# A change to a kernel

A Trainium2 kernel in Tile. Each change is traced through the code before it is run; then its result is given, and at the end why.

## The inputs

From the reference program:

~~~python
D_MODEL = 1024
BATCH = 1
SEQ = 256
DEPTH = 2
CHUNK = 128
N_SGU_GROUPS = 8
SGU_WIDTH = D_MODEL
SGU_GROUP = SGU_WIDTH // N_SGU_GROUPS
DIFF_HEAD_DIM = 64
N_DIFF_HEADS = D_MODEL // (2 * DIFF_HEAD_DIM)
DIFF_QK_WIDTH = N_DIFF_HEADS * 2 * DIFF_HEAD_DIM
DIFF_V_WIDTH = N_DIFF_HEADS * 2 * DIFF_HEAD_DIM
Q_BLOCK = 128
ROPE_THETA = 10000.0
N_BRANCH = 2
IN_WIDTH = 2 * SGU_WIDTH + 2 * DIFF_QK_WIDTH + DIFF_V_WIDTH + N_BRANCH * D_MODEL
SPLITS = [SGU_WIDTH, 2 * SGU_WIDTH, 2 * SGU_WIDTH + DIFF_QK_WIDTH,
          2 * SGU_WIDTH + 2 * DIFF_QK_WIDTH,
          2 * SGU_WIDTH + 2 * DIFF_QK_WIDTH + DIFF_V_WIDTH]
D_FF = 2816
ALPHA = (2.0 * DEPTH) ** 0.25
BETA = (8.0 * DEPTH) ** -0.25
LN_EPS = 1e-5
kernel_name = "hybrid_sgu_diffattn_macaron_deepnorm"
_drawn_inputs = setup_inputs
def setup_inputs(seed: int = 0) -> dict:
    key = jax.random.key(seed)
    ks = jax.random.split(key, 20)
    f32 = jnp.float32
    nrm = lambda k, shape, s: jax.random.normal(k, shape, f32) * s
    x = jax.random.normal(ks[0], (BATCH, SEQ, D_MODEL), f32)
    w_in = nrm(ks[1], (DEPTH, D_MODEL, IN_WIDTH), D_MODEL ** -0.5)
    gate_b = nrm(ks[2], (DEPTH, N_BRANCH, D_MODEL), 0.02)
    sgu_ln_g = 1.0 + nrm(ks[3], (DEPTH, SGU_WIDTH), 0.02)
    sgu_ln_b = nrm(ks[4], (DEPTH, SGU_WIDTH), 0.02)
    sgu_w = nrm(ks[5], (DEPTH, N_SGU_GROUPS, CHUNK, CHUNK), CHUNK ** -0.5)
    sgu_b = 1.0 + nrm(ks[6], (DEPTH, N_SGU_GROUPS, CHUNK), 0.02)
    lam = nrm(ks[7], (DEPTH, 4, DIFF_HEAD_DIM), 0.1)
    diff_ln_g = 1.0 + nrm(ks[8], (DEPTH, 2 * DIFF_HEAD_DIM), 0.02)
    w_branch = jnp.concatenate([
        nrm(ks[9], (DEPTH, 1, SGU_WIDTH, D_MODEL), BETA * SGU_WIDTH ** -0.5),
        nrm(ks[10], (DEPTH, 1, DIFF_V_WIDTH, D_MODEL), BETA * DIFF_V_WIDTH ** -0.5)], axis=1)
    w_out = nrm(ks[11], (DEPTH, D_MODEL, D_MODEL), BETA * D_MODEL ** -0.5)
    ffn_w1 = nrm(ks[12], (DEPTH, 2, D_MODEL, D_FF), D_MODEL ** -0.5)
    ffn_w3 = nrm(ks[13], (DEPTH, 2, D_MODEL, D_FF), D_MODEL ** -0.5)
    ffn_w2 = nrm(ks[14], (DEPTH, 2, D_FF, D_MODEL), BETA * D_FF ** -0.5)
    ln_g = 1.0 + nrm(ks[15], (DEPTH, 3, D_MODEL), 0.02)
    ln_b = nrm(ks[16], (DEPTH, 3, D_MODEL), 0.02)
    return {"x": x, "w_in": w_in, "gate_b": gate_b, "sgu_ln_g": sgu_ln_g,
            "sgu_ln_b": sgu_ln_b, "sgu_w": sgu_w, "sgu_b": sgu_b, "lam": lam,
            "diff_ln_g": diff_ln_g, "w_branch": w_branch, "w_out": w_out,
            "ffn_w1": ffn_w1, "ffn_w3": ffn_w3, "ffn_w2": ffn_w2,
            "ln_g": ln_g, "ln_b": ln_b}
def setup_inputs(seed=0):
    import zlib
    import numpy as np
    out = dict(_drawn_inputs(seed))
    spreads = {}
    factors = {'gate_b': 8.0,
     'sgu_ln_g': 161.768,
     'sgu_ln_b': 161.522,
     'sgu_b': 96.049,
     'lam': 3.78,
     'diff_ln_g': 33.259}
    for name, (base, spread) in spreads.items():
        noise = np.random.default_rng([zlib.crc32(name.encode()), seed]).standard_normal(out[name].shape)
        drawn = base * np.exp(spread * noise) if base else spread * noise
        out[name] = __import__('jax').numpy.asarray(drawn.astype(out[name].dtype))
    for name, factor in factors.items():
        out[name] = (out[name] * factor).astype(out[name].dtype)
    return out
~~~

## The kernel

This version passes the check below.

~~~python
import math
from contextlib import ExitStack, contextmanager, nullcontext
import numpy as np
import concourse.bass as bass
import concourse.tile as tile
from concourse import mybir
from concourse._compat import with_exitstack
from concourse.masks import make_causal_mask, make_identity
F32 = mybir.dt.float32
F32R = mybir.dt.float32r
BF16 = mybir.dt.bfloat16
I32 = mybir.dt.int32
U16 = mybir.dt.uint16
AF = mybir.ActivationFunctionType
ALU = mybir.AluOpType
AX = mybir.AxisListType
P = 128
D = 1024
T = 256
NT = T // P
KT = D // P
DEPTH = 2
DFF = 2816
FT = DFF // P
FB = 4
HEADS = 8
HD = 64
GROUPS = 8
ALPHA = (2.0 * DEPTH) ** 0.25
EPS = 1e-5
CH = 2048
HC = CH // 2
NEG = -1e30
ROPE_THETA = 10000.0
STEP = 1000
WARM = 37
BIG = 3e38
RAW, HL = 4, 8
RSQRT_START = -554050368.0
def lambda_init(layer):
    return 0.8 - 0.6 * math.exp(-0.3 * layer)
@with_exitstack
def trunk(ctx, tc, x, xT, w13a, w13b, w2, wb, wqk, wa, wbr, wo, gateb, sgug, sgub, sguwT, sgubias, lam, diffg,
          lng, lnb, lngT, lnbT, cosT, sinT, out):
    nc = tc.nc
    V, A, G, PE = nc.vector, nc.scalar, nc.gpsimd, nc.tensor
    ctx.enter_context(tc.manual_schedule(engines={mybir.EngineType.PE}))
    const = ctx.enter_context(tc.tile_pool(name="const", bufs=1))
    raw_pool = ctx.enter_context(tc.tile_pool(name="raw", bufs=RAW))
    hi_pool = ctx.enter_context(tc.tile_pool(name="hi", bufs=HL))
    lo_pool = ctx.enter_context(tc.tile_pool(name="lo", bufs=HL))
    xs = ctx.enter_context(tc.tile_pool(name="xs", bufs=2))
    act = ctx.enter_context(tc.tile_pool(name="act", bufs=27))
    res = ctx.enter_context(tc.tile_pool(name="res", bufs=2))
    tmp = ctx.enter_context(tc.tile_pool(name="tmp", bufs=2))
    small = ctx.enter_context(tc.tile_pool(name="small", bufs=3))
    psum = ctx.enter_context(tc.tile_pool(name="psum", bufs=4, space=bass.MemoryType.PSUM))
    serial = [0]
    def name(s):
        serial[0] += 1
        return f"{s}_{serial[0]}"
    def bank():
        return psum.tile([P, 512], F32, tag="main", name=name("bank"))
    def side_bank():
        return psum.tile([P, 512], F32, tag="side", name=name("sbank"))
    def slots(s, n, dtype=F32):
        return [act.tile([P, 512], dtype, tag="slot", name=name(s)) for _ in range((n + 1) // 2)]
    def view(tiles, per=2):
        return lambda k: tiles[k // per][:, (k % per) * T : (k % per + 1) * T]
    def both(k):
        return x_cat[k // 4][:, k % 4]
    def parts(f):
        return (lambda k: f(k)[:, :T]), (lambda k: f(k)[:, T:])
    def t512(s, n=2):
        return tmp.tile([P, 512], F32, tag="main", name=name(s), bufs=n)
    def s512(s, n=4):
        return tmp.tile([P, 512], F32, tag="side", name=name(s), bufs=n)
    def sm(s, n, dtype=F32, bufs=2):
        return small.tile([P, n], dtype, tag=f"{s}{n}", name=name(s), bufs=bufs)
    chunk = [0]
    def step():
        chunk[0] += 1
        tc.cur_priority = chunk[0] * STEP
    tc.cur_priority = 0
    @contextmanager
    def soon():
        was = tc.cur_priority
        tc.cur_priority = max(0, was - 2 * STEP)
        yield
        tc.cur_priority = was
    clock = [0.0]
    tasks = []
    def beat(w):
        clock[0] += w
        for task in list(tasks):
            if task[0] <= clock[0]:
                turn(task)
    def turn(task):
        try:
            task[0] = clock[0] + next(task[1])
        except StopIteration:
            tasks.remove(task)
    def beside(task, delay):
        tasks.append([clock[0] + delay, task])
    def finish_tasks():
        while tasks:
            for task in list(tasks):
                turn(task)
    latest, added, emptied, silu, turned_by, loaded, spread = [None, None], [None], [None], [None], [None], [None], [None]
    def behind(ins):
        return tc.issue_after(ins) if ins is not None else nullcontext()
    def stream(src, width=CH, sub=HC, lent=(), after=(None, None)):
        step()
        raw = raw_pool.tile([P, CH], F32, tag="raw", name=name("raw"))
        loaded[0] = nc.sync.dma_start(raw[:, :width], src).ins
        out = []
        for o in range(0, width, HC):
            if o // HC in lent:
                hi, lo = ([act.tile([P, 512], F32R, tag="slot", name=name(n)) for _ in range(2)] for n in ("lhi", "llo"))
                at = [(hi[j], lo[j]) for j in range(2)]
            else:
                hi = hi_pool.tile([P, HC], F32R, tag="hi", name=name("whi"))
                lo = lo_pool.tile([P, HC], F32R, tag="lo", name=name("wlo"))
                at = [(hi[:, p : p + sub], lo[:, p : p + sub]) for p in range(0, HC, sub)]
            for p, (h, w) in zip(range(0, HC, sub), at):
                r = raw[:, o + p : o + p + sub]
                with behind(latest[0]):
                    A.activation(h, r, AF.Copy)
                with behind(after[o // HC] or latest[1]):
                    V.tensor_tensor(out=w, in0=r, in1=h.bitcast(F32), op=ALU.subtract)
            out.append((hi, lo))
        return out
    def planes(v):
        return v.bitcast(U16).rearrange("p (w c) -> p w c", w=2)
    def numbers(v):
        return v.bitcast(U16).rearrange("p (c w) -> p w c", w=2)
    def parted(src, out):
        for w in range(2):
            G.tensor_copy(out=planes(out)[:, w], in_=numbers(src)[:, w])
    def moved(src, out):
        for w in range(2):
            nc.sync.dma_start(planes(out)[:, w].rearrange("p (k t) -> p k t", t=P), planes(src)[:, w], transpose=True)
    def joined(src, out, eng):
        for w in range(2):
            eng.tensor_copy(out=numbers(out)[:, w], in_=planes(src)[:, w])
    def transposed(src, out, via, first, second, eng):
        parted(src, out)
        yield first
        with behind(loaded[0]):
            moved(out, via)
        yield second
        with behind(added[0]) if eng is V else nullcontext():
            joined(via, out, eng)
    def split(hi, lo, src):
        a = A.activation(hi, src, AF.Copy)
        return a.ins, V.tensor_tensor(out=lo, in0=src, in1=hi.bitcast(F32), op=ALU.subtract).ins
    def rsqrt(v, eps):
        ve, y = sm("ve", 1), sm("yi", 1, I32)
        V.tensor_scalar(out=ve, in0=v, scalar1=eps, scalar2=None, op0=ALU.add)
        V.tensor_scalar(out=y, in0=ve.bitcast(I32), scalar1=-0.5, scalar2=RSQRT_START, op0=ALU.mult, op1=ALU.add)
        y = y.bitcast(F32)
        for e in (-26 / 27, -8 / 9, -2 / 3):
            a, z = sm("nwa", 1), sm("nwy", 1)
            V.tensor_scalar(out=a, in0=y, scalar1=y, scalar2=ve, op0=ALU.mult, op1=ALU.mult)
            V.tensor_scalar(out=z, in0=a, scalar1=3.0 * 2.0 ** e, scalar2=y, op0=ALU.subtract, op1=ALU.mult)
            y = z
        return y
    def rsqrt4(v, scale):
        ve, y = sm("ve", 4), sm("yi", 4, I32)
        G.tensor_scalar(out=ve, in0=v, scalar1=scale, scalar2=None, op0=ALU.mult)
        G.tensor_scalar(out=y, in0=ve.bitcast(I32), scalar1=-0.5, scalar2=RSQRT_START, op0=ALU.mult, op1=ALU.add)
        y = y.bitcast(F32)
        for e in (-26 / 27, -8 / 9, -2 / 3):
            a, z = sm("nwa", 4), sm("nwy", 4)
            G.tensor_tensor(out=a, in0=y, in1=y, op=ALU.mult)
            G.tensor_tensor(out=a, in0=a, in1=ve, op=ALU.mult)
            G.tensor_scalar(out=a, in0=a, scalar1=3.0 * 2.0 ** e, scalar2=None, op0=ALU.subtract)
            G.tensor_tensor(out=z, in0=a, in1=y, op=ALU.mult)
            y = z
        return y
    def three(ps, xh, xl, w_hi, w_lo, start, stop):
        for n, (w, xx) in enumerate([(w_hi, xh), (w_lo, xh), (w_hi, xl)]):
            PE.matmul(ps, xx, w, start=start and n == 0, stop=stop and n == 2)
    def gemm_a2(srcs, xc, zs, rs=lambda: s512("r"), scale=1.0):
        b, got = [], []
        for src in srcs:
            got += stream(src)
            for hi, _ in got[-2:]:
                b.append(bank())
                for k in range(KT):
                    PE.matmul(b[-1], hi[:, k * P : (k + 1) * P], xc(k), start=k == 0, stop=False)
                beat(0.65)
        for n, (_, lo) in enumerate(got):
            s = slice(n % 2 * T, (n % 2 + 1) * T)
            if n % 2 == 0:
                r, z = rs(), zs(n // 2)
            for k in range(KT):
                PE.matmul(b[n][:, :T], lo[:, k * P : (k + 1) * P], xc(k)[:, :T], start=False, stop=k == KT - 1)
            emptied[0] = A.activation(r[:, s], b[n][:, T:], AF.Copy, scale=scale).ins
            if scale == 1.0:
                a = V.tensor_tensor(out=z[:, s], in0=b[n][:, :T], in1=r[:, s], op=ALU.add)
            else:
                a = V.scalar_tensor_tensor(out=z[:, s], in0=b[n][:, :T], scalar=scale, in1=r[:, s], op0=ALU.mult,
                                           op1=ALU.add)
            added[0] = a.ins
            beat(0.35)
            if n % 2:
                yield n // 2, z
    def rows_b(ps, t, k0, piece, xh, xl, kts, c0=0, n=512):
        hi, lo = piece
        for j in range(2):
            k, o = k0 + j, j * 512 + c0
            wh, wl = (w[j][:, c0 : c0 + n] if isinstance(w, list) else w[:, o : o + n] for w in (hi, lo))
            three(ps[:, :n], xh(k)[:, t * P : (t + 1) * P], xl(k)[:, t * P : (t + 1) * P], wh, wl,
                  k == 0, k == kts - 1)
        beat(n / 1024)
    def gemm_b(src, kts, xh, xl, done, tail=4, last=()):
        blocks = [[(bank(), c, n) for c, n in (last if t else ()) or ((0, 512),)] for t in range(NT)]
        held = []
        for c in range(0, kts, 4):
            nk = min(4, kts - c)
            for i, piece in enumerate(stream(src[:, c * 512 : (c + nk) * 512], nk * 512)):
                k = c + 2 * i
                if k >= kts - tail:
                    held.append((k, piece))
                    continue
                for t in range(NT):
                    for ps, o, n in blocks[t]:
                        rows_b(ps, t, k, piece, xh, xl, kts, o, n)
        for t in range(NT):
            for ps, o, n in blocks[t]:
                for k, piece in held:
                    rows_b(ps, t, k, piece, xh, xl, kts, o, n)
                done(t, ps[:, :n], o, n)
    def gemm_b2(srcs, xh, xl, done, norm=None):
        lent, after = [()] * 4, [(None, None)] * 4
        if norm:
            lent = [(0, 1), (0,), (), ()]
            after[1:3] = (None, norm.ends[0]), (norm.ends[0], norm.ends[0])
        ps = [[bank() for _ in range(2)] for _ in range(NT)]
        got = [[None] * 4 for _ in range(2)]
        for t in range(NT):
            for c in range(2):
                if norm:
                    norm.ready(t, c)
                    after[3] = [norm.xlo.get((0, 1))] * 2
                for m in range(2):
                    n = 2 * c + m
                    if t == 0:
                        got[m][2 * c : 2 * c + 2] = stream(srcs[m][:, c * CH : (c + 1) * CH], sub=512, lent=lent[n],
                                                           after=after[n])
                    for i in range(2 * c, 2 * c + 2):
                        rows_b(ps[t][m], t, 2 * i, got[m][i], xh, xl, KT)
            with behind(latest[0] if t == 0 else None):
                done(t, ps[t])
    def gemm_first(srcs, done):
        step()
        ps = [[bank() for _ in range(2)] for _ in range(NT)]
        raw = [[raw_pool.tile([P, CH], F32, tag="raw", name=name("raw")) for _ in range(2)] for _ in range(2)]
        for k0, nk in ((0, 1), (1, 1), (2, 1), (3, 1), (4, 2), (6, 2)):
            xr = slots("xraw", 2)[0][:, : nk * T]
            nc.sync.dma_start(xr, xT[:, k0 * T : (k0 + nk) * T])
            c, k = k0 // 4, k0 % 4
            if nk == 2 or k % 2 == 0:
                w = [[p.tile([P, HC], F32R, tag=n, name=name("w" + n)) for p, n in ((hi_pool, "hi"), (lo_pool, "lo"))]
                     for _ in range(2)]
            for m in range(2):
                (A if k0 + m == 0 else nc.sync).dma_start(raw[c][m][:, k * 512 : (k + nk) * 512],
                                                          srcs[m][:, k0 * 512 : (k0 + nk) * 512])
            x = x_cat[c][:, k : k + nk]
            split(x[:, :, :T], x[:, :, T:], xr.rearrange("p (k t) -> p k t", k=nk))
            ws = [[[v[:, (k + j) % 2 * 512 : (k + j) % 2 * 512 + 512] for v in w[m]] for m in range(2)]
                  for j in range(nk)]
            for j in range(nk):
                for m in range(2):
                    split(*ws[j][m], raw[c][m][:, (k + j) * 512 : (k + j + 1) * 512])
            end = k0 + nk == KT
            for ts in ((0,), (1,)) if end else ((0, 1),):
                for j in range(nk):
                    for m in range(2):
                        hi, lo = ws[j][m]
                        for y, o in ((hi, 0), (hi, T), (lo, 0)):
                            for t in ts:
                                PE.matmul(ps[t][m], x[:, j, o + t * P : o + (t + 1) * P], y,
                                          start=k0 + j == 0 and o == 0 and y is hi,
                                          stop=k0 + j == KT - 1 and y is lo)
                        beat(0.25 * len(ts))
                if end:
                    done(ts[0], ps[ts[0]])
    warm = const.tile([P, P], BF16, name="warm")
    V.memset(warm, 0.0)
    A.activation(sm("first", 1), warm[:, :1], AF.Silu)
    b = side_bank()
    for _ in range(WARM):
        PE.matmul(b[:, :P], warm, warm, start=True, stop=True)
    x_cat = [xs.tile([P, 4, 512], F32R, tag="x", name=name("x")) for _ in range(2)]
    ident = const.tile([P, P], F32, name="ident")
    make_identity(nc, ident)
    mask = const.tile([P, T], F32, name="mask")
    cos_t = const.tile([P, T], F32, name="cos_t")
    sin_t = const.tile([P, T], F32, name="sin_t")
    dgs = const.tile([P, DEPTH], F32, name="dgs")
    gbh = const.tile([P, DEPTH, 2, KT], F32, name="gbh")
    ln_g, ln_b = (const.tile([P, DEPTH, 3, KT], F32, name=n) for n in ("ln_g", "ln_b"))
    neg_lam = []
    x_tok = [res.tile([P, D], F32, tag="y", name=name("xtok")) for _ in range(NT)]
    def setup(after):
        G.memset(mask[:, :P], 0.0)
        make_causal_mask(nc, mask[:, P:], NEG)
        lam_t = s512("lam").rearrange("p (l f d) -> p l f d", l=DEPTH, f=4)
        for dst, src in ((x_tok[0], x[:P, :]), (x_tok[1], x[P:, :]), (cos_t, cosT), (sin_t, sinT), (dgs, diffg),
                         (gbh, gateb), (ln_g, lngT), (ln_b, lnbT), (lam_t, lam.partition_broadcast(P))):
            first = dst
            while len(first.shape) > 2:
                first = first[:, 0]
            V.tensor_copy(first[:, :1], after)
            G.dma_start(dst, src)
        yield 12
        with behind(added[0]):
            V.tensor_scalar(out=gbh, in0=gbh, scalar1=0.5, scalar2=None, op0=ALU.mult)
        pr = s512("lampr").rearrange("p (l f d) -> p l f d", l=DEPTH, f=4)[:, :, :2]
        for j in range(2):
            with behind(added[0]):
                V.tensor_tensor(out=pr[:, :, j], in0=lam_t[:, :, 2 * j], in1=lam_t[:, :, 2 * j + 1], op=ALU.mult)
        ls = const.tile([P, DEPTH, 2], F32, name="ls")
        V.tensor_reduce(out=ls, in_=pr, op=ALU.add, axis=AX.X)
        A.activation(ls, ls, AF.Exp)
        for l in range(DEPTH):
            nl = const.tile([P, 1], F32, name=f"neg_lam{l}")
            V.tensor_scalar(out=nl, in0=ls[:, l, 1:2], scalar1=ls[:, l, 0:1], scalar2=-lambda_init(l),
                            op0=ALU.subtract, op1=ALU.add)
            neg_lam.append(nl)
            with behind(added[0]):
                V.tensor_scalar(out=dgs[:, l : l + 1], in0=dgs[:, l : l + 1], scalar1=1.0 - lambda_init(l),
                                scalar2=None, op0=ALU.mult)
    def bc_load(src, after):
        t = res.tile([P, D], F32, tag="bc", name=name("bc"), bufs=2)
        V.tensor_copy(t[:, :1], after)
        spread[0] = G.dma_start(t, src.partition_broadcast(P)).ins
        return t
    class Norm:
        def __init__(self, l, i, scale, eps, after, last=False):
            self.scale, self.eps, self.last, self.done = scale, eps, last, set()
            self.ends, self.xlo = [None] * NT, {}
            self.gT, self.bT = (v[:, l, i] for v in (ln_g, ln_b))
            self.y = x_tok
            self.group = 256 if last else 512
            self.st = [sm("st", D // self.group * 6, bufs=2) for _ in range(NT)]
            self.g, self.b = bc_load(lng[l, i], after), bc_load(lnb[l, i], after)
            if last:
                A.activation(self.g, self.g, AF.Copy, scale=-0.5)
                self.minus = s512("minus")
                A.activation(self.minus[:, :P], ident, AF.Copy, scale=-1.0)
                self.eps_t = self.minus[:, 2 * P : 2 * P + 1]
                V.memset(self.eps_t, eps)
                with behind(silu[0]):
                    A.activation(sm("first", 1), mask[:, :1], AF.Sqrt)
            else:
                self.x = [xs.tile([P, 4, 512], F32R, tag="x", name=name("x")) for _ in range(2)]
        def part(self, t, c, ps):
            s = slice(c, c + ps.shape[1])
            with behind(self.xlo.get((0, 0))):
                V.scalar_tensor_tensor(out=self.y[t][:, s], in0=self.y[t][:, s], scalar=self.scale, in1=ps,
                                       op0=ALU.mult, op1=ALU.add)
            for o in range(s.start, s.stop, self.group):
                g = o // self.group * 6
                V.bn_stats(out=self.st[t][:, g : g + 6], in_=self.y[t][:, o : o + self.group])
            if self.last and t == NT - 1 and s.stop < D:
                V.tensor_tensor(out=self.y[t][:, s], in0=self.y[t][:, s], in1=self.g[:, s], op=ALU.mult)
        def finish(self, t, waits):
            y = self.y[t]
            mv = sm("mv", 2)
            V.bn_aggr(out=mv, in_=self.st[t])
            if not self.last:
                r = rsqrt(mv[:, 1:2], self.eps)
                for s in (slice(0, 512), slice(512, D)):
                    self.ends[t] = V.tensor_scalar(out=y[:, s], in0=y[:, s], scalar1=mv[:, 0:1], scalar2=r,
                                                   op0=ALU.subtract, op1=ALU.mult).ins
                beside(self.turned(t, waits), 0)
                return
            cuts = [slice(*c) for c in ((768, D), (512, 768), (0, 512))]
            ve, sd, r, a = (sm(n, 1) for n in ("ve", "nwy", "nwa", "nwy"))
            G.tensor_scalar(out=ve, in0=mv[:, 1:2], scalar1=self.eps, scalar2=None, op0=ALU.add)
            A.activation(sd, mv[:, 1:2], AF.Sqrt, bias=self.eps_t)
            rows = [y[:, s] for s in cuts]
            if t == NT - 1:
                rows[1:] = [side_bank()[:, : s.stop - s.start] for s in cuts[1:]]
                for b, s in zip(rows[1:], cuts[1:]):
                    PE.matmul(b, ident, y[:, s], start=True, stop=False)
                diag = self.minus[:, P : 2 * P]
                A.activation(diag, self.minus[:, :P], AF.Copy, scale=mv[:, 0:1])
                for b, s in zip(rows[1:], cuts[1:]):
                    PE.matmul(b, diag, self.g[:, s], start=False, stop=True)
            for s in cuts[: 1 if t == NT - 1 else 3]:
                V.scalar_tensor_tensor(out=y[:, s], in0=y[:, s], scalar=mv[:, 0:1], in1=self.g[:, s],
                                       op0=ALU.subtract, op1=ALU.mult)
            V.reciprocal(out=r, in_=sd)
            V.tensor_scalar(out=a, in0=r, scalar1=r, scalar2=ve, op0=ALU.mult, op1=ALU.mult)
            V.tensor_scalar(out=r, in0=a, scalar1=3.0, scalar2=r, op0=ALU.subtract, op1=ALU.mult)
            for n, (s, v) in enumerate(zip(cuts, rows)):
                V.scalar_tensor_tensor(out=y[:, s], in0=v, scalar=r, in1=self.b[:, s], op0=ALU.mult, op1=ALU.add)
                (nc.sync, A)[n % 2].dma_start(out[t * P : (t + 1) * P, s], y[:, s])
        def turned(self, t, waits):
            for h in range(2):
                yield waits[h]
                self.turn(t, h)
            yield 8
            with behind(self.xlo[1, 1]):
                for v, op in ((self.g, ALU.mult), (self.b, ALU.add)):
                    V.tensor_tensor(out=self.y[t], in0=self.y[t], in1=v, op=op)
        def ready(self, t, h):
            assert (t, h) in self.done, (t, h)
        def turn(self, t, h):
            self.done.add((t, h))
            b = side_bank()
            for k in range(4):
                PE.transpose(b[:, k * P : (k + 1) * P], self.y[t][:, h * 512 + k * P : h * 512 + (k + 1) * P], ident)
            xf = s512("xf")
            hi, lo = (self.x[h][:, :, o + t * P : o + (t + 1) * P] for o in (0, T))
            with soon():
                for k in range(4):
                    s, f = slice(k * P, (k + 1) * P), slice(h * 4 + k, h * 4 + k + 1)
                    A.activation(xf[:, s], b[:, s], AF.Identity, scale=self.gT[:, f], bias=self.bT[:, f])
                with behind((None, self.ends[1])[h] if t == 0 else None):
                    last = split(hi, lo, xf.rearrange("p (k t) -> p k t", k=4))
            self.xlo[t, h] = last[1]
            if (t, h) == (1, 1):
                latest[:] = last
        def close(self):
            nonlocal x_cat
            if not self.last:
                x_cat = self.x
            return self
    def ffn(l, f, i, norm, last=False):
        xh, xl = parts(both)
        h_hi = [act.tile([P, 512], F32R, tag="slot", name=name("hhi")) for _ in range(FT // 2)]
        h_lo = [act.tile([P, 512], F32R, tag="slot", name=name("hlo")) for _ in range(FT // 2)]
        hh, hl = view(h_hi), view(h_lo)
        def front(t, ps):
            p = act.tile([P, 2, 512], F32, tag="val", name=name("planes"), bufs=2)
            s = p[:, 1]
            A.activation(s, ps[0], AF.Silu)
            V.tensor_tensor(out=s, in0=s, in1=ps[1], op=ALU.mult)
            beside(turned(t, s, p), 0)
        def turned(t, s, p):
            yield from transposed(s, p[:, 0], p[:, 1], 17, 6, G)
            x = p[:, 0].rearrange("p (k t) -> p k t", k=4)
            yield 6
            for j in range(2):
                hi, lo = (v[j].rearrange("p (k t) -> p k t", k=2)[:, :, t * P : (t + 1) * P] for v in (h_hi, h_lo))
                f = x[:, 2 * j : 2 * j + 2]
                with behind(silu[0]):
                    A.activation(hi, f, AF.Copy)
                with behind(added[0]):
                    V.tensor_tensor(out=lo, in0=f, in1=hi.bitcast(F32), op=ALU.subtract)
        if norm is None:
            gemm_first([w13b[l, f, 0], w13b[l, f, 1]], front)
        else:
            gemm_b2([w13b[l, f, 0], w13b[l, f, 1]], xh, xl, front, norm=norm)
        for j in range(FB, FT, 2):
            for m, z in gemm_a2([w13a[l, f, j - FB + m] for m in range(2)], both, lambda m: t512("silu")):
                s = z[:, :T]
                silu[0] = A.activation(s, s, AF.Silu).ins
                V.tensor_tensor(out=s, in0=s, in1=z[:, T:], op=ALU.mult)
                split(hh(j + m), hl(j + m), s)
                if norm is None and j + m == FB:
                    beside(setup(s[:, :1]), 0)
        ln = Norm(l, i, 2.0 * ALPHA, 4.0 * EPS, s[:, :1], last)
        gemm_b(w2[l, f, 0], FT, hh, hl, lambda t, p, c, n: ln.part(t, 0, p))
        def done(t, p, c, n):
            ln.part(t, 512 + c, p)
            if c + n == 512:
                ln.finish(t, ((2, 1.5), (2, 1))[t])
        gemm_b(w2[l, f, 1], FT, hh, hl, done, tail=14, last=((0, 256), (256, 256)) if last else ())
        return ln.close()
    def mixer(l, i, norm):
        xh, xl = parts(both)
        V_, VAL_ = 0, 1
        U_, GA_, GB_ = 0, 1, 2
        val = [act.tile([P, 2, 512], F32, tag="val", name=name("val"), bufs=2) for _ in range(NT)]
        def got_val(t, ps):
            for h in range(2):
                A.activation(val[t][:, h], ps[h], AF.Copy)
        gemm_b2([wb[l, VAL_, 0], wb[l, VAL_, 1]], xh, xl, got_val, norm=norm)
        hb = slots("hb", 2 * KT, F32R)
        def rope(src, scale, last=False):
            (_, z), = gemm_a2([src], both, lambda m: slots("z", 2)[0], lambda: t512("r"), scale)
            sw, r = t512("swap"), slots("qk", 2)[0]
            for q in range(4):
                o, i = q * 32, (q ^ 1) * 32
                nc.sync.dma_start(sw[o : o + 32, :], z[i : i + 32, :])
            r3, z3, s3 = (v.rearrange("p (j t) -> p j t", j=2) for v in (r, z, sw))
            c, s = (v.unsqueeze(1).to_broadcast([P, 2, T]) for v in (cos_t, sin_t))
            V.tensor_tensor(out=r3, in0=z3, in1=c, op=ALU.mult)
            turned_by[0] = G.tensor_tensor(out=s3, in0=s3, in1=s, op=ALU.mult).ins
            def rest():
                with behind(None if last else added[0]):
                    V.tensor_tensor(out=r, in0=r, in1=sw, op=ALU.add)
                yield 0
            beside(rest(), 1.25 if last else 1.55)
            return r
        def attend(hp, qT, kT):
            mx, sums = sm("mx", 8), sm("sums", 8)
            c4 = sm("c", 4)
            rc = sm("rc", 4)
            def rows(z, m, j, o, n):
                return z[m * HD : (m + 1) * HD, j * T + o : j * T + o + n]
            def scores(t):
                nk = (t + 1) * P
                banks = [side_bank() for _ in range(2)]
                for j in range(2):
                    for m in range(2):
                        PE.matmul(banks[m][:, j * nk : (j + 1) * nk], rows(qT, m, j, t * P, P), rows(kT, m, j, 0, nk),
                                  start=True, stop=True)
                return banks
            def exps(t, banks):
                nk = (t + 1) * P
                pp = []
                for m in range(2):
                    o = m * 4 + t * 2
                    p = s512("pp", 4)[:, : 2 * nk]
                    for j in range(2):
                        s, a = slice(j * nk, (j + 1) * nk), slice(o + j, o + j + 1)
                        V.tensor_tensor_reduce(out=p[:, s], in0=banks[m][:, s], in1=mask[:, T - nk :], scale=-1.0,
                                               scalar=BIG, op0=ALU.add, op1=ALU.min, accum_out=mx[:, a])
                        A.activation(p[:, s], p[:, s], AF.Exp, bias=mx[:, a], scale=-1.0, accum_out=sums[:, a])
                    pp.append(p)
                return pp
            def less(t, pp, out):
                nk = (t + 1) * P
                for j in range(2):
                    s = slice(j * nk, (j + 1) * nk)
                    V.scalar_tensor_tensor(out=out[:, s], in0=pp[1][:, s], scalar=c4[:, t * 2 + j : t * 2 + j + 1],
                                            in1=pp[0][:, s], op0=ALU.mult, op1=ALU.add)
                return out
            banks = [scores(t) for t in (1, 0)]
            second, first = exps(1, banks[0]), exps(0, banks[1])
            V.reciprocal(out=rc, in_=sums[:, 4:])
            V.scalar_tensor_tensor(out=c4, in0=rc, scalar=neg_lam[l], in1=sums[:, :4], op0=ALU.mult, op1=ALU.mult)
            d1, d0, aT1 = (slots(n, 2)[0] for n in ("d", "d", "aT"))
            d0, aT0 = d0[:, :T], d0[:, T:]
            less(1, second, d1)
            less(0, first, d0)
            yield 2.9
            with behind(turned_by[0]):
                for d, a in ((d1, aT1), (d0, aT0)):
                    parted(d, a)
            yield 1.6
            for d, a in ((d1, aT1), (d0, aT0)):
                moved(a, d)
            yield 3.3
            with behind(emptied[0]):
                for d, a in ((d1, aT1), (d0, aT0)):
                    for w in range(2):
                        A.activation(numbers(a)[:, w], planes(d)[:, w], AF.Copy)
            yield 0.9
            b = side_bank()
            for j in range(2):
                h = hp * 2 + j
                v = [val[c][:, h // 4, (h % 4) * P : (h % 4 + 1) * P] for c in range(2)]
                PE.matmul(b[:, j * P : (j + 1) * P], aT0[:, j * P : (j + 1) * P], v[0], start=True, stop=True)
                for c in range(2):
                    PE.matmul(b[:, T + j * P : T + (j + 1) * P], aT1[:, (j * 2 + c) * P : (j * 2 + c + 1) * P],
                               v[c], start=c == 0, stop=c == 1)
            on = slots("on", 2)[0]
            A.activation(on, b, AF.Copy)
            ss, s2 = sm("ss", 4), sm("s2", 4)
            A.activation(s2, sums[:, :4], AF.Square, scale=(2 * HD * EPS) ** 0.5)
            for q in range(4):
                s = slice(q * P, (q + 1) * P)
                A.activation(b[:, s], b[:, s], AF.Square, accum_out=ss[:, q : q + 1])
            yield 2
            with behind(turned_by[0]):
                G.tensor_tensor(out=ss, in0=s2, in1=ss, op=ALU.add)
            r = rsqrt4(ss, 1.0 / (2 * HD))
            yield 2.6
            for q in range(4):
                s = slice(q * P, (q + 1) * P)
                with behind(emptied[0]):
                    A.activation(on[:, s], on[:, s], AF.Copy, scale=r[:, q : q + 1])
            yield 1
            onT = slots("onT", 2)[0]
            yield from transposed(on, onT, on, 10, 0.3, V)
            yield 0.3
            dl = dgs[:, l : l + 1]
            for j in range(2):
                hi, lo = (hb[hp * 2 + j][:, o : o + T].rearrange("p (t c) -> p t c", t=NT) for o in (0, T))
                f = onT.rearrange("p (t j c) -> p j t c", t=NT, j=2)[:, j]
                with behind(emptied[0]):
                    A.activation(hi, f, AF.Copy, scale=dl)
                with behind(added[0]):
                    V.scalar_tensor_tensor(out=lo, in0=f, scalar=dl, in1=hi.bitcast(F32), op0=ALU.mult,
                                            op1=ALU.subtract)
        for hp in range(HEADS // 2):
            qT = rope(wqk[l, hp, 0], HD ** -0.5)
            kT = rope(wqk[l, hp, 1], 1.0, hp == HEADS // 2 - 1)
            beside(attend(hp, qT, kT), 4.5)
        gates = []
        for br, sec in ((0, GA_), (1, GB_)):
            gt = slots("gate", KT)
            gates.append(gt)
            for c in range(KT // 2):
                (_, b), = gemm_a2([wa[l, sec, c]], both, lambda m: t512("gz"), lambda: t512("r"))
                for n in range(2):
                    s = slice(n * T, (n + 1) * T)
                    A.activation(gt[c][:, s], b[:, s], AF.Tanh, scale=0.5,
                                 bias=gbh[:, l, br, c * 2 + n : c * 2 + n + 1])
        g_bc, b_bc = (bc_load(v[l], gates[0][0][:, :1]) for v in (sgug, sgub))
        vg = [act.tile([P, 2, 512], F32, tag="val", name=name("vg"), bufs=2) for _ in range(NT)]
        vst = [sm("vst", 12, bufs=2) for _ in range(NT)]
        for h in range(2):
            def got_v(t, ps, c, n):
                A.activation(vg[t][:, h], ps, AF.Gelu)
                V.bn_stats(out=vst[t][:, h * 6 : h * 6 + 6], in_=vg[t][:, h])
            gemm_b(wb[l, V_, h], KT, xh, xl, got_v)
        for t in range(NT):
            mv = sm("mv", 2)
            V.bn_aggr(out=mv, in_=vst[t])
            r = rsqrt(mv[:, 1:2], EPS)
            for h in range(2):
                s = slice(h * 512, h * 512 + 512)
                V.scalar_tensor_tensor(out=vg[t][:, h], in0=vg[t][:, h], scalar=mv[:, 0:1], in1=g_bc[:, s],
                                        op0=ALU.subtract, op1=ALU.mult)
                V.scalar_tensor_tensor(out=vg[t][:, h], in0=vg[t][:, h], scalar=r, in1=b_bc[:, s],
                                        op0=ALU.mult, op1=ALU.add)
        wsT, bsb = slots("wsT", 4), slots("bsb", 4)
        for h in range(2):
            s = slice(h * 512, h * 512 + 512)
            with behind(spread[0]):
                G.dma_start(wsT[h], sguwT[l][:, s])
            G.affine_select(out=wsT[h], in_=wsT[h], compare_op=ALU.is_ge, fill=0.0, base=0,
                            pattern=[[0, GROUPS // 2], [1, P]], channel_multiplier=-1)
            G.dma_start(bsb[h], sgubias[l][s].partition_broadcast(P))
        ha = slots("ha", 2 * KT, F32R)
        def spatial(gp, uu):
            b = side_bank()
            for j in range(2):
                g = gp * 2 + j
                s = slice((g % 4) * P, (g % 4 + 1) * P)
                for t in range(NT):
                    PE.matmul(b[:, j * T + t * P : j * T + (t + 1) * P], vg[t][:, g // 4, s], wsT[g // 4][:, s],
                               start=True, stop=True)
            s1 = s512("sgu", 4)
            bias = bsb[gp // 2][:, (gp % 2) * T : (gp % 2 + 1) * T].rearrange("p (j t) -> p j t", j=2)
            for t in range(NT):
                V.tensor_tensor(out=s1.rearrange("p (j n t) -> p j n t", j=2, n=2)[:, :, t],
                                 in0=b.rearrange("p (j n t) -> p j n t", j=2, n=2)[:, :, t], in1=bias, op=ALU.add)
            V.tensor_tensor(out=s1, in0=s1, in1=uu, op=ALU.mult)
            for j in range(2):
                h = ha[gp * 2 + j]
                split(h[:, :T], h[:, T:], s1[:, j * T : (j + 1) * T])
            yield 0
        for gp in range(GROUPS // 2):
            uu = slots("u", 2)[0]
            (_, uu), = gemm_a2([wa[l, U_, gp]], both, lambda m: uu)
            A.activation(uu, uu, AF.Gelu)
            beside(spatial(gp, uu), 3)
        def branch(br, h):
            for c in range(0, KT // 2, 2):
                for m, b in gemm_a2([wbr[l, br, c + m] for m in range(2)], lambda k: h[k], lambda m: t512("bz")):
                    g = gates[br][c + m]
                    V.scalar_tensor_tensor(out=g, in0=g, scalar=1.0, in1=b, op0=ALU.add, op1=ALU.mult)
                    yield c + m, g
        for _ in branch(1, hb):
            pass
        m_hi, m_lo = slots("mhi", KT, F32R), slots("mlo", KT, F32R)
        for c, m in branch(0, ha):
            V.tensor_tensor(out=m, in0=m, in1=gates[1][c], op=ALU.add)
            split(m_hi[c], m_lo[c], m)
        ln = Norm(l, i, 2.0 * ALPHA, 4.0 * EPS, m[:, :1])
        def done(t, ps):
            for h in range(2):
                ln.part(t, h * 512, ps[h])
            ln.finish(t, ((2, 1.5), (2, 1))[t])
        gemm_b2([wo[l, 0], wo[l, 1]], view(m_hi), view(m_lo), done)
        return ln.close()
    norm = None
    for l in range(DEPTH):
        norm = ffn(l, 0, 0, norm)
        norm = mixer(l, 1, norm)
        norm = ffn(l, 1, 2, norm, last=l == DEPTH - 1)
_INS = ["x", "xT", "w13a", "w13b", "w2", "wb", "wqk", "wa", "wbr", "wo", "gateb", "sgug", "sgub", "sguwT", "sgubias",
        "lam", "diffg", "lng", "lnb", "lngT", "lnbT", "cosT", "sinT"]
def _layout(i):
    c = np.ascontiguousarray
    L = DEPTH
    f = {k: np.asarray(v) for k, v in i.items()}
    x = f["x"].reshape(T, D)
    o = {"x": x, "xT": c(x.reshape(T, KT, P).transpose(2, 1, 0)).reshape(P, KT * T)}
    def cols(w):
        k, n = w.shape[-2:]
        w = w.reshape(*w.shape[:-2], k // P, P, n // P, P)
        a = w.ndim
        return w.transpose(*range(a - 4), a - 2, a - 3, a - 4, a - 1)
    def pairs(w):
        w = cols(w)
        lead = w.shape[:-4]
        n = w.shape[-4]
        w = w.reshape(*lead, n // 2, 2, P, KT, P)
        a = w.ndim
        return c(w.transpose(*range(a - 4), a - 3, a - 4, a - 2, a - 1)).reshape(*lead, n // 2, P, CH)
    def halves(w):
        k, n = w.shape[-2:]
        w = w.reshape(*w.shape[:-2], k // P, P, n // 512, 512)
        a = w.ndim
        w = c(w.transpose(*range(a - 4), a - 2, a - 3, a - 4, a - 1))
        return w.reshape(*w.shape[:-2], (k // P) * 512)
    nb = FB * P
    w1, w3 = f["ffn_w1"], f["ffn_w3"]
    o["w13a"] = c(np.stack([cols(w1[..., nb:]), cols(w3[..., nb:])], axis=4)).reshape(L, 2, FT - FB, P, CH)
    o["w13b"] = c(np.concatenate([halves(w1[..., :nb]), halves(w3[..., :nb])], axis=2))
    o["w2"] = halves(f["ffn_w2"])
    u, v, q, k, val, ga, gb = (f["w_in"][:, :, s * D : (s + 1) * D] for s in range(7))
    o["wb"] = np.stack([halves(w) for w in (v, val)], axis=1)
    o["wqk"] = np.stack([pairs(w) for w in (q, k)], axis=2)
    o["wa"] = np.stack([pairs(w) for w in (u, ga, gb)], axis=1)
    o["wbr"] = pairs(f["w_branch"])
    o["wo"] = halves(f["w_out"])
    o["gateb"] = c(f["gate_b"].reshape(L, 2, KT, P).transpose(3, 0, 1, 2))
    o["sgug"], o["sgub"] = f["sgu_ln_g"], f["sgu_ln_b"]
    o["sguwT"] = c(f["sgu_w"].transpose(0, 3, 1, 2)).reshape(L, P, GROUPS * P)
    o["sgubias"] = f["sgu_b"].reshape(L, GROUPS * P)
    o["lam"] = f["lam"]
    o["diffg"] = c(f["diff_ln_g"].T)
    o["lng"], o["lnb"] = f["ln_g"], f["ln_b"]
    for k in ("lng", "lnb"):
        o[k + "T"] = c(o[k].reshape(L, 3, KT, P).transpose(3, 0, 1, 2))
    inv = np.float32(ROPE_THETA) ** (-np.arange(0, HD, 2, dtype=np.float32) / np.float32(HD))
    ang = np.arange(T, dtype=np.float32)[:, None] * inv.astype(np.float32)[None, :]
    cs = np.cos(ang.astype(np.float64)).astype(np.float32).T
    sn = np.sin(ang.astype(np.float64)).astype(np.float32).T
    o["cosT"] = c(np.concatenate([cs, cs, cs, cs]))
    o["sinT"] = c(np.concatenate([-sn, sn, -sn, sn]))
    return o
def kernel(**inputs):
    import concourse.bacc as bacc
    from concourse.bass_utils import run_bass_kernel_spmd
    arrays = _layout(inputs)
    nc = bacc.Bacc("TRN2", target_bir_lowering=False, num_devices=1)
    feed, args = {}, []
    for n in _INS:
        a = np.ascontiguousarray(arrays[n])
        feed[f"in_{n}"] = a
        args.append(nc.dram_tensor(f"in_{n}", a.shape, mybir.dt.from_np(a.dtype), kind="ExternalInput").ap())
    out = nc.dram_tensor("out_x", (T, D), F32, kind="ExternalOutput").ap()
    with tile.TileContext(nc) as tc:
        trunk(tc, *args, out)
    r = run_bass_kernel_spmd(nc, [feed], core_ids=[0])
    return r.results[0]["out_x"].reshape(1, T, D)
~~~

## The check

Each version is built for the chip and then run in the instruction-level simulator with its race detector on. The run must end, and the outputs must be finite and agree with the reference within bounds. A version can fail by a data race, a semaphore race, a deadlock, NaN or inf, wrong values, a read of memory that it has not written, or a refusal by the build. The simulator fills memory that was never written with NaN and refuses most reads of bytes that still belong to an earlier tile. Tile gives a tile its slot at its first write; tiles of one tag take their slots in the order in which the code first writes them, while other ready work may be reordered; a deadlock over slots is found when the kernel is built.

## Change 1, to the kernel above

~~~diff
--- before.py
+++ after.py
@@ -22,7 +22,9 @@
 DEPTH = 2
 DFF = 2816
 FT = DFF // P
-FB = 4
+NB = 5
+FB = 4 * NB
+FA = FB - 4
 HEADS = 8
 HD = 64
 GROUPS = 8
@@ -436,35 +438,41 @@
         h_hi = [act.tile([P, 512], F32R, tag="slot", name=name("hhi")) for _ in range(FT // 2)]
         h_lo = [act.tile([P, 512], F32R, tag="slot", name=name("hlo")) for _ in range(FT // 2)]
         hh, hl = view(h_hi), view(h_lo)
-        def front(t, ps):
-            p = act.tile([P, 2, 512], F32, tag="val", name=name("planes"), bufs=2)
-            s = p[:, 1]
-            A.activation(s, ps[0], AF.Silu)
-            V.tensor_tensor(out=s, in0=s, in1=ps[1], op=ALU.mult)
-            beside(turned(t, s, p), 0)
-        def turned(t, s, p):
-            yield from transposed(s, p[:, 0], p[:, 1], 17, 6, G)
+        def front(n, wait):
+            def done(t, ps):
+                pool, tag = ((act, "val"), (res, "bc"))[n % 2]
+                p = pool.tile([P, D], F32, tag=tag, name=name("planes"), bufs=2).rearrange("p (w c) -> p w c", w=2)
+                s = p[:, 1]
+                silu[0] = A.activation(s, ps[0], AF.Silu).ins
+                added[0] = V.tensor_tensor(out=s, in0=s, in1=ps[1], op=ALU.mult).ins
+                beside(turned(n, t, s, p, wait[t]), 0)
+                if norm is None and (n, t) == (1, 0):
+                    beside(setup(s[:, :1]), 0)
+            return done
+        def turned(n, t, s, p, wait):
+            yield from transposed(s, p[:, 0], p[:, 1], wait, 0.6, G)
             x = p[:, 0].rearrange("p (k t) -> p k t", k=4)
-            yield 6
+            yield 0.6
             for j in range(2):
-                hi, lo = (v[j].rearrange("p (k t) -> p k t", k=2)[:, :, t * P : (t + 1) * P] for v in (h_hi, h_lo))
+                k = (n * 4 if n < NB - 1 else FT - 4) // 2 + j
+                hi, lo = (v[k].rearrange("p (k t) -> p k t", k=2)[:, :, t * P : (t + 1) * P] for v in (h_hi, h_lo))
                 f = x[:, 2 * j : 2 * j + 2]
                 with behind(silu[0]):
                     A.activation(hi, f, AF.Copy)
                 with behind(added[0]):
                     V.tensor_tensor(out=lo, in0=f, in1=hi.bitcast(F32), op=ALU.subtract)
-        if norm is None:
-            gemm_first([w13b[l, f, 0], w13b[l, f, 1]], front)
-        else:
-            gemm_b2([w13b[l, f, 0], w13b[l, f, 1]], xh, xl, front, norm=norm)
-        for j in range(FB, FT, 2):
-            for m, z in gemm_a2([w13a[l, f, j - FB + m] for m in range(2)], both, lambda m: t512("silu")):
+        for n in range(NB):
+            srcs = [w13b[l, f, m * NB + n] for m in range(2)]
+            if n == 0 and norm is None:
+                gemm_first(srcs, front(n, (10.3, 10.3)))
+            else:
+                gemm_b2(srcs, xh, xl, front(n, (13.3, 10.3)), norm=norm if n == 0 else None)
+        for j in range(FA, FT - 4, 2):
+            for m, z in gemm_a2([w13a[l, f, j - FA + m] for m in range(2)], both, lambda m: t512("silu")):
                 s = z[:, :T]
                 silu[0] = A.activation(s, s, AF.Silu).ins
                 V.tensor_tensor(out=s, in0=s, in1=z[:, T:], op=ALU.mult)
                 split(hh(j + m), hl(j + m), s)
-                if norm is None and j + m == FB:
-                    beside(setup(s[:, :1]), 0)
         ln = Norm(l, i, 2.0 * ALPHA, 4.0 * EPS, s[:, :1], last)
         gemm_b(w2[l, f, 0], FT, hh, hl, lambda t, p, c, n: ln.part(t, 0, p))
         def done(t, p, c, n):
@@ -594,7 +602,7 @@
         for hp in range(HEADS // 2):
             qT = rope(wqk[l, hp, 0], HD ** -0.5)
             kT = rope(wqk[l, hp, 1], 1.0, hp == HEADS // 2 - 1)
-            beside(attend(hp, qT, kT), 4.5)
+            beside(attend(hp, qT, kT), 4.5 + 2 * hp)
         gates = []
         for br, sec in ((0, GA_), (1, GB_)):
             gt = slots("gate", KT)
@@ -705,10 +713,10 @@
         a = w.ndim
         w = c(w.transpose(*range(a - 4), a - 2, a - 3, a - 4, a - 1))
         return w.reshape(*w.shape[:-2], (k // P) * 512)
-    nb = FB * P
-    w1, w3 = f["ffn_w1"], f["ffn_w3"]
-    o["w13a"] = c(np.stack([cols(w1[..., nb:]), cols(w3[..., nb:])], axis=4)).reshape(L, 2, FT - FB, P, CH)
-    o["w13b"] = c(np.concatenate([halves(w1[..., :nb]), halves(w3[..., :nb])], axis=2))
+    w13 = f["ffn_w1"], f["ffn_w3"]
+    a, b = FA * P, (FT - 4) * P
+    o["w13a"] = c(np.stack([cols(w[..., a:b]) for w in w13], axis=4)).reshape(L, 2, FT - FB, P, CH)
+    o["w13b"] = c(np.concatenate([halves(np.concatenate([w[..., :a], w[..., b:]], axis=-1)) for w in w13], axis=2))
     o["w2"] = halves(f["ffn_w2"])
     u, v, q, k, val, ga, gb = (f["w_in"][:, :, s * D : (s + 1) * D] for s in range(7))
     o["wb"] = np.stack([halves(w) for w in (v, val)], axis=1)
~~~

### Trace

1. Hunks in order.
 - Constants: `NB = 5`, `FB = 20`, `FA = 16`; `FT` is 22.
 - `ffn`: `front` and `turned` take a block index. Planes alternate between `act` tag "val" and `res` tag "bc". `setup` starts from block 1, t 0. Five 512-column blocks replace one, and `gemm_a2` covers only tiles 16 and 17. The waits are 13.3/10.3, 0.6 and 0.6.
 - `mixer`: the delay of `attend` goes from 4.5 to `4.5 + 2 * hp`.
 - `_layout`: `w13a` holds columns 16 and 17; `w13b` holds the rest.

2. Layout. `a = 2048` and `b = 2304`. Columns `:a` plus `b:` number 2048 + 512 = 2560, so `halves` gives 5 blocks per matrix and 10 after the concatenation. `srcs = w13b[l, f, m * NB + n]` reaches 0..4 and 5..9. `w13a` has 256 columns, so two pieces, reshaped to `FT - FB` = 2 and indexed `j - FA + m` = 0, 1. In `turned`, n = 0..3 gives k = 2n + j = 0..7; n = 4 gives 18 // 2 + j = 9, 10; `gemm_a2` fills tile 8. All 11 tiles are covered once.

3. The order of tracing depends on the beat clock, so the beats are counted. `rows_b` ends with `beat(n / 1024)` outside its j loop: 0.5 per call. `gemm_b2` makes 16 calls, hence 8 beats, with t 0 done at 4. `gemm_first` makes 6 + 1 + 1 = 8, with `done` at 7 and 8. `gemm_a2` with two sources takes 4 beats, with one source 2 (at 0.65, 1.3, 1.65, 2.0).

4. Planes slots, two per tag. Block 0, t 0 after a norm: done 4, parted 4.5, moved at 18 (17.8), joined 19, split 20. Block 2 t 0 is done at 20, and its tile comes just after those tasks. After `gemm_first`: 7.25 + 10.3 = 17.55, so 18, 19, 20 again. Block 1 t 0: 12.5, 26, 27, 28, and block 3 t 0 takes its slot at 28. The previous norm's "bc" tiles get their last reads at 11.5 (0.5, then 2, 1, 8), before block 1 asks at 12. These hold.

5. Block 4: t 0 starts at 36.5, moves at 50, joins at 51, splits at 52. t 1 starts at 40.65, then 51, 52, 53. `gemm_a2` ends at 44. `gemm_b` runs nine unheld pieces times two t, 9 beats, so k = 18 is first read at 53 for t 0 and at 54 for t 1. Both splits are traced before their reads. Block 3 splits at 43.3 and 44.5, and k = 12 is read from 50 on.

6. At 44 `Norm` asks for two "bc" tiles while block 3 t 1 has its split still to be traced at 44.5. Does that make a cycle? The first write `V.tensor_copy(t[:, :1], after)` needs the planes' release. ACT and VectorE are not under `manual_schedule`, so the split can go first. No cycle shows.

7. New operands: `p.rearrange("p (w c) -> p w c", w=2)` is [128, 2, 512] as before. The GpSimd copies stay in SBUF. In `gemm_b2` without norm, eight pieces fit `HL = 8` and the four banks are refilled after `front` reads them. `setup` starts after block 1 t 0 at about 12 beats; its tables `cos_t`, `gbh` and `neg_lam` are used in the mixer, long afterwards. No fault there.

8. Mixer delay. Question: does each `attend` still write `hb` before `for _ in branch(1, hb)` reads it? Take 0 at the first rope. Each rope takes 2 beats, so `beside(attend(...))` for hp = 3 comes at 16. Gates: 8 calls of 2, ending at 32. `gemm_b` for v: 4 pieces × 2 t × 0.5 = 4 per half, two halves, ending at 40. u: 4 calls of 2, ending at 48. `branch(1, hb)` begins at 48, and its first loop calls `PE.matmul(b[-1], hi[...], xc(k), ...)` for k = 0..7, which includes `hb[6]` and `hb[7]`.

9. Before the change hp = 3 is due at 20.5, and the generator steps at 20.65, 23.65, 25.3, 28.65, 29.65, about 31.65–32, 34.5–35, 35.5–36, then the 10 gives 45.65–46.65, and the final split falls by about 47.3. That is just under 48.

10. After the change hp = 3 is due at 16 + 10.5 = 26.5.
 - 26.65: scores and exps, `yield 2.9`.
 - 29.65: parted, `yield 1.6`.
 - 31.3: moved, `yield 3.3` to 34.6.
 - 35: joined, `yield 0.9`.
 - 36: the value matmuls, `yield 2`.
 - 38 (or 38.5): `rsqrt4`, `yield 2.6`.
 - 40.65 (or 41.3): scaling of `on`, `yield 1`.
 - 41.65–42.65: `parted(on, onT)`, then `yield first` with first = 10.
 - Not before 51.65: moved, then 0.3, joined, 0.3, and the activation that writes `hb[6]` and `hb[7]` past 52.

 The branch has issued reads of both from 48 on.

11. Does anything close the gap? `finish_tasks` would drain the list, but no printed line calls it, and `branch` has no assertion like `norm.ready`. The only writer of `hb[hp * 2 + j]` is the end of `attend`. Earlier heads: hp = 2 is due at 12 + 8.5 = 20.5, the old time for hp = 3, so it finishes by 47.3; hp 0 and 1 finish sooner. Only the last head is late. The matmuls stand in code order ahead of the writes. Dependencies come from access history, so a later write becomes a write-after-read against the matmul and cannot feed it.

12. Weighing. The FFN rearrangement traces clean, with margins of one beat or less. The mixer delay pushes the last head's `hb` tiles about 4 beats behind their first reader, on every schedule because it is fixed by code order. The first fault met should be a read of `hb[6]` before anything has written it. Since a tile gets its slot at its first write, the report could take the form of a stall in the build, but the nature of the fault is an unwritten read.

Verdict before the run: it reads memory that it has not written, or goes out of bounds (chance of passing: 5 in 100).

### Result

The version read memory that it had not written, or went out of bounds.

~~~text
RuntimeError: Attempt to read data for sbuf tensor hb_315_1914 (id: 295) accessed memory that's potentially conflicting with
  - wsT_645_3434 (line 69, id: 569)
~~~

## Trying a fix

Steps 10 and 11 found this fault: `hb_315_1914` (id 295) is read before the late `attend` writes it, and `wsT_645_3434` (id 569) holds those bytes. A repair must trace the write before beat 48; shortening the ten-beat wait keeps the stagger.

~~~diff
--- before.py
+++ after.py
@@ -589,5 +589,5 @@
             yield 1
             onT = slots("onT", 2)[0]
-            yield from transposed(on, onT, on, 10, 0.3, V)
+            yield from transposed(on, onT, on, 10 - 2.5 * hp, 0.3, V)
             yield 0.3
             dl = dgs[:, l : l + 1]
~~~

For hp = 3 the wait becomes 2.5: the second `parted` falls by 42.65, `moved` by 45.3, the join by 45.65 and the split by 46.0, ahead of 48. Earlier heads finish sooner. `onT` now first appears near `wsT` and `bsb`, so the 27 slots are the new risk, though their releases are traced earlier. The feed-forward blocks, with narrow beat margins, may still hide a second fault. Chance of passing: 82 in 100.

The patched version passed the check.

The patch cures the fault on the run's evidence, though not tried on a chip. It gives up up to 7.5 beats of wait between `parted` and `moved`. A `finish_tasks()` call before `branch(1, hb)` is another place, untested, so "must trace the write before beat 48" is false: before the branch's first matmul suffices. The first write of `onT` near `wsT` comes from change 1, and the patch leaves it where it was.

## Why change 1 failed

The rule comes from the description of the check and from step 11: a tile gets its slot at its first write, and a write traced after a read cannot feed it. Before the change only the beat counts, the flat delay of 4.5 and the yields together, kept the write ahead of the read, with no assertion behind them. A chip would give wrong values too (not run): the matmuls would multiply other data, because the issued order itself is wrong.

The trace in hindsight. The trace's forecast was right. Steps 8 to 11 decided it, and they hold on recount: the due times, the yields of hp = 3 and the branch's start at 48.

The result settles the doubt in step 12 over a build stall: the program was built and the simulator refused the read. The FFN rearrangement of steps 3 to 7 stands unaltered in the patched version, which passed; that supports those steps.

To carry over. When a change lengthens a delay in a hand-written task clock, or brings a consumer forward in it, recount every yield to the last write that the consumer reads and compare it with the beat at which the consumer is traced, for the last loop trip first.
